# Two-layer hybrid transformer with gated FFNs, bidirectional mLSTM, Fourier and convolution mixing

A Trainium2 kernel in Tile, and a series of changes to it. Each change is traced through the code, then its result is given.

The kernel keeps 256 image tokens and 256 context tokens feature-major, as eight [128, 512] tiles `ys`, and takes them through two layers of FFN, mixer and FFN, the context tokens dropping out in the last mixer. Each weight chunk that `wchunk` fetches is loaded into a "raw" slot and split into F32R `hi` and `lo` parts by ScalarE and VectorE, and `mm3` sums three TensorE products per k-tile into a PSUM bank. Long-lived operands use 41 slots of tag "S", short-lived ones 13 slots of tag "A", and constants such as `pc` sit in the `bufs=1` pool `cst`. The start-up loop over `half` multiplies `wada` by the conditioning vector, adds the position table to `ys`, writes the first operand `U`, and prefetches the first FFN chunks into `ready`. Semaphore waits derived from each tile's reads and writes order the engines, and a slot is reused only after every access to its earlier tile.

## The inputs

The reference program's inputs, by name, type and shape:

~~~text
x: float32 [1, 256, 1024]
c: float32 [1, 1024]
ctx: float32 [1, 256, 1024]
c_ctx: float32 [1024]
w_ada: float32 [2, 1024, 9216]
b_ada: float32 [2, 9216]
ln_g: float32 [2, 3, 1024]
ln_b: float32 [2, 3, 1024]
ffn_w1: float32 [2, 2, 1024, 2816]
ffn_w3: float32 [2, 2, 1024, 2816]
ffn_w2: float32 [2, 2, 2816, 1024]
w_in: float32 [2, 1024, 10256]
b_gates: float32 [2, 16]
qk_conv_w: float32 [2, 5, 2048]
mh_norm_g: float32 [2, 1024]
dw_w: float32 [2, 31, 1024]
dw_b: float32 [2, 1024]
conv_norm_g: float32 [2, 1024]
conv_norm_b: float32 [2, 1024]
w_branch: float32 [2, 3, 1024, 1024]
w_out: float32 [2, 1024, 1024]
~~~

## The kernel

This version passes the check below.

~~~python
import math
from contextlib import ExitStack
import numpy as np
import concourse.bass as bass
from concourse import mybir
F32 = mybir.dt.float32
F32R = mybir.dt.float32r
AF = mybir.ActivationFunctionType
ALU = mybir.AluOpType
PSUM = bass.MemoryType.PSUM
L = 2
P = 128
D = 1024
KT = 8
TX = 256
NH = 4
DH = 256
FF = 2816
FT = 22
GROUPS = [range(0, 6), range(6, 14), range(14, 22)]
QKC = 5
DWC = 31
ALPHA = (2 * L) ** 0.25
EPS = 1e-5
GRID_W = 64
C_ADA = 0
C_LNG = 72
C_LNB = 96
C_QK = 120
C_MH = 200
C_DW = 208
C_DWB = 456
C_CNG = 464
C_CNB = 472
C_BG = 480
NPC = 481
T_Q, T_K, T_O, T_F, T_CV, T_CG, T_MG = 0, 8, 16, 24, 32, 40, 48
NST = 72
XR = slice(0, TX)
CR = slice(TX, 2 * TX)
def hybrid_kernel(tc, x, ctx, pos, cc, wada, pcol, w1, w3, w2a, w2b, wst, wv, wg, wbr, wout, dfc, dft, idn, out):
    nc = tc.nc
    es = ExitStack()
    cst = es.enter_context(tc.tile_pool(name="cst", bufs=1))
    wp = es.enter_context(tc.tile_pool(name="wp", bufs=4))
    sp = es.enter_context(tc.tile_pool(name="sp", bufs=1))
    sm = es.enter_context(tc.tile_pool(name="sm", bufs=1))
    mmp = es.enter_context(tc.tile_pool(name="mmp", bufs=4, space=PSUM))
    atp = es.enter_context(tc.tile_pool(name="atp", bufs=4, space=PSUM))
    drp = es.enter_context(tc.tile_pool(name="drp", bufs=1, space=bass.MemoryType.DRAM))
    cnt = [0]
    def nm(s):
        cnt[0] += 1
        return f"{s}_{cnt[0]}"
    def slot(name, w=512, dt=F32):
        return sp.tile([P, 516], dt, tag="S", bufs=NS, name=nm(name))[:, :w]
    def aslot(name, w=512, dt=F32):
        return sp.tile([P, 516], dt, tag="A", bufs=NA, name=nm(name))[:, :w]
    def own(name, bufs, w=512, full=512):
        return sp.tile([P, full], F32, tag=name, bufs=bufs, name=nm(name))[:, :w]
    def small(name, w, bufs=1):
        return sm.tile([P, w], F32, tag=name, bufs=bufs, name=nm(name))
    def bank(pool, name):
        return pool.tile([P, 512], F32, tag="ps", name=nm(name))
    act = nc.scalar.activation
    V = nc.vector
    PE = nc.tensor
    ident = cst.tile([P, P], F32, name="ident")
    nc.sync.dma_start(out=ident, in_=idn)
    sc = cst.tile([P, KT, 32], F32, name="sc")
    cct = cst.tile([P, KT, 2], F32, name="cct")
    nc.sync.dma_start(out=cct, in_=cc)
    pc = cst.tile([P, L, NPC], F32, name="pc")
    onem = cst.tile([P, P], F32, name="onem")
    nc.gpsimd.memset(onem, 1.0 / D)
    ones = cst.tile([P, TX], F32, name="ones")
    nc.gpsimd.memset(ones, 1.0)
    mhalf = cst.tile([P, 8], F32, name="mhalf")
    nc.gpsimd.memset(mhalf, -0.5)
    nc.gpsimd.memset(sc, 0.0)
    act(sc[:, :, 0:2], cct, AF.Silu)
    RT = cst.tile([P, 512], F32, name="RT")
    RM = cst.tile([P, 512], F32, name="RM")
    RMh = cst.tile([P, 512], F32R, name="RMh")
    RMl = cst.tile([P, 512], F32R, name="RMl")
    identr = cst.tile([P, P], F32R, name="identr")
    V.tensor_copy(identr, ident)
    me = cst.tile([P, 2], F32, name="me")
    nc.gpsimd.memset(RT, 0.0)
    nc.gpsimd.memset(RM, 0.0)
    nc.gpsimd.memset(me, 0.0)
    ada = [cst.tile([P, 9, 2, KT], F32, name=f"ada{l}") for l in range(L)]
    mod = [cst.tile([P, 3, 2, 2, KT], F32, name=f"mod{l}") for l in range(L)]
    lng = cst.tile([P, L, 2, 24], F32, name="lng")
    qkw = cst.tile([P, L, 80], F32, name="qkw")
    dww = cst.tile([P, L, 256], F32, name="dww")
    mhg = cst.tile([P, L, KT], F32, name="mhg")
    def col(l, c):
        return pc[:, l, c:c + 1]
    def prep_params():
        for l in range(L):
            V.tensor_scalar(lng[:, l, 0, :], pc[:, l, C_LNG:C_LNG + 24], ALPHA, None, op0=ALU.mult)
            V.tensor_scalar(lng[:, l, 1, :], pc[:, l, C_LNB:C_LNB + 24], ALPHA, None, op0=ALU.mult)
            V.tensor_copy(qkw[:, l, 0:40], pc[:, l, C_QK:C_QK + 40])
            V.tensor_scalar(qkw[:, l, 40:80], pc[:, l, C_QK + 40:C_QK + 80], DH ** -0.5, None, op0=ALU.mult)
            V.tensor_scalar(dww[:, l, 0:248], pc[:, l, C_DW:C_DW + 248], 0.5, None, op0=ALU.mult)
            V.tensor_scalar(mhg[:, l, :], pc[:, l, C_MH:C_MH + 8], 0.5, None, op0=ALU.mult)
    queue = []
    busy = [False]
    def bg(n):
        if busy[0]:
            return
        busy[0] = True
        while n > 0 and queue:
            try:
                next(queue[0])
                n -= 1
            except StopIteration:
                queue.pop(0)
        busy[0] = False
    def flush():
        while queue:
            bg(1)
    rate = [0.0]
    debt = [0.0]
    def tick():
        debt[0] += rate[0]
        n = int(debt[0])
        debt[0] -= n
        bg(n)
    def wchunk(src, w=1024):
        tick()
        with tc.high_priority(offset=PRE):
            raw = wp.tile([P, 1024], F32, tag="raw", bufs=NR, name=nm("raw"))[:, :w]
            nc.sync.dma_start(out=raw, in_=src)
            hi = wp.tile([P, 1024], F32R, tag="hi", bufs=NW, name=nm("whi"))[:, :w]
            lo = wp.tile([P, 1024], F32R, tag="lo", bufs=NW, name=nm("wlo"))[:, :w]
            act(hi, raw, AF.Copy)
            V.tensor_tensor(lo, raw, hi.bitcast(F32), op=ALU.subtract)
        return hi, lo
    def split_into(h, l, src):
        act(h, src, AF.Copy)
        V.tensor_tensor(l, src, h.bitcast(F32), op=ALU.subtract)
    def mm3(ps, W, X, ks, cs, first=True, last=True):
        n = len(ks)
        for i, kt in enumerate(ks):
            wh = W[0][:, i * P:(i + 1) * P]
            wl = W[1][:, i * P:(i + 1) * P]
            xh, xl = X[kt][0][:, cs], X[kt][1][:, cs]
            PE.matmul(ps, wh, xh, start=first and i == 0, stop=False)
            PE.matmul(ps, wh, xl, start=False, stop=False)
            PE.matmul(ps, wl, xh, start=False, stop=last and i == n - 1)
    def proj(tiles, X, nk, T, halves):
        parts = [XR, CR] if halves and T == 512 else [slice(0, T)]
        for r in parts:
            for ps, W, *x_only in tiles:
                if r == XR or not any(x_only):
                    mm3(ps[:, r], W, X, range(nk), r)
    def streams(T):
        return [(0, XR)] if T == TX else [(0, XR), (1, CR)]
    def ada_job(l, v):
        ps = bank(atp, "adaps")
        for kt in range(KT):
            raw = wp.tile([P, 1024], F32, tag="raw", bufs=NR, name=nm("araw"))
            nc.sync.dma_start(out=raw, in_=wada[l, kt * P:(kt + 1) * P, v * D:(v + 1) * D])
            for j in range(4):
                PE.matmul(ps[32 * j:32 * j + 32, 0:256], sc[:, kt, :], raw[:, 256 * j:256 * j + 256],
                          start=kt == 0, stop=kt == KT - 1)
            yield
        rows = own("adar", 1, 256, 256)
        act(rows, ps[:, 0:256], AF.Copy)
        pt = bank(atp, "adat")
        for hf in range(2):
            PE.transpose(pt[:, hf * P:(hf + 1) * P], rows[:, hf * P:(hf + 1) * P], ident)
        view = pt[:, 0:256].rearrange("p (hf j q) -> p j hf q", hf=2, j=4)
        for s in range(2):
            V.tensor_tensor(ada[l][:, v, s, :].rearrange("p (j hf) -> p j hf", hf=2), view[:, :, :, s],
                            pc[:, l, C_ADA + 8 * v:C_ADA + 8 * v + 8].rearrange("p (j hf) -> p j hf", hf=2),
                            op=ALU.add)
        sub, kind = divmod(v, 3)
        if kind == 2 and sub != 1:
            V.tensor_scalar(ada[l][:, v, :, :], ada[l][:, v, :, :], 0.5, None, op0=ALU.mult)
        if kind == 1:
            for s in range(2):
                sh, scl = ada[l][:, v - 1, s, :], ada[l][:, v, s, :]
                A, B = mod[l][:, sub, 0, s, :], mod[l][:, sub, 1, s, :]
                pl, ps_ = (l, sub - 1) if sub else (l - 1, 2)
                g = pc[:, pl, C_LNG + 8 * ps_:C_LNG + 8 * ps_ + 8]
                b = pc[:, pl, C_LNB + 8 * ps_:C_LNB + 8 * ps_ + 8]
                V.scalar_tensor_tensor(A, scl, 1.0, g, op0=ALU.add, op1=ALU.mult)
                V.scalar_tensor_tensor(B, scl, 1.0, b, op0=ALU.add, op1=ALU.mult)
                V.tensor_tensor(B, B, sh, op=ALU.add)
        yield
    def modcol(l, sub, which, s, dt):
        return mod[l][:, sub, which, s, dt:dt + 1]
    def gatecol(l, sub, s, dt):
        return ada[l][:, 3 * sub + 2, s, dt:dt + 1]
    class Norm:
        def __init__(self):
            self.acc = {}
        def add(self, s, y):
            if s not in self.acc:
                a = self.acc[s] = own("acc", 2)
                act(a[:, 256:512], y, AF.Square)
                V.tensor_copy(a[:, 0:256], y)
                return
            a = self.acc[s]
            q = own("sq", 2, 256, 256)
            act(q, y, AF.Square)
            V.tensor_tensor(a[:, 0:256], a[:, 0:256], y, op=ALU.add)
            V.tensor_tensor(a[:, 256:512], a[:, 256:512], q, op=ALU.add)
        def stats(self, s):
            ps = bank(atp, "lnps")
            PE.matmul(ps, onem, self.acc[s], start=True, stop=True)
            tr = own("lnT", 1)
            V.transpose(tr, ps)
            v = tr.rearrange("p (b j) -> p b j", j=32)
            red = small("lnred", 16, 2)
            V.tensor_tensor(red[:, 0:8], v[:, 0:8, 0], v[:, 0:8, 0], op=ALU.mult)
            V.scalar_tensor_tensor(red[:, 8:16], v[:, 8:16, 0], EPS, red[:, 0:8], op0=ALU.add, op1=ALU.subtract)
            rr = small("lnrr", 16, 2)
            nc.gpsimd.tensor_tensor(rr[:, 0:8], red[:, 8:16], mhalf, op=ALU.pow)
            V.scalar_tensor_tensor(rr[:, 8:16], v[:, 0:8, 0], -1.0, rr[:, 0:8], op0=ALU.mult, op1=ALU.mult)
            bc = own("lnbc", 2)
            V.transpose(bc.rearrange("p (b j) -> p b j", j=32), rr.unsqueeze(2).to_broadcast([P, 16, 32]))
            return bc
    def norm_tile(bc, y):
        V.tensor_tensor(y, y, bc[:, 0:256], op=ALU.mult)
        V.tensor_tensor(y, y, bc[:, 256:512], op=ALU.add)
    def new_operand(T):
        return [(slot("opH", T, F32R), slot("opL", T, F32R)) for _ in range(KT)]
    def modulate(src, U, dt, l, sub, s, r):
        u = own("u", 3, 256, 256)
        act(u, src, AF.Identity, scale=modcol(l, sub, 0, s, dt), bias=modcol(l, sub, 1, s, dt))
        split_into(U[dt][0][:, r], U[dt][1][:, r], u)
    def ln_close(bc, s, r, ys, nxt, U):
        for dt in range(KT):
            y = ys[dt][:, r]
            norm_tile(bc, y)
            modulate(y, U, dt, nxt[0], nxt[1], s, r)
    later = []
    def rescale(ys, l, j, T):
        for dt in range(KT):
            y = ys[dt][:, 0:T]
            act(y, y, AF.Identity, scale=lng[:, l, 0, 8 * j + dt:8 * j + dt + 1],
                bias=lng[:, l, 1, 8 * j + dt:8 * j + dt + 1])
    def run_later():
        while later:
            later.pop(0)()
    def ln_output(N, ys, l, j):
        bc = N.stats(0)
        hs = []
        for dt in range(KT):
            y = ys[dt][:, XR]
            norm_tile(bc, y)
            act(y, y, AF.Identity, scale=col(l, C_LNG + 8 * j + dt), bias=col(l, C_LNB + 8 * j + dt))
            if dt % 4 == 3:
                for tt in range(2):
                    ps = bank(atp, "outps")
                    for i in range(4):
                        PE.transpose(ps[:, i * P:(i + 1) * P], ys[dt - 3 + i][:, tt * P:(tt + 1) * P], ident)
                    o = aslot("outs")
                    act(o, ps, AF.Copy)
                    nc.sync.dma_start(out=out[tt * P:(tt + 1) * P, (dt - 3) * P:(dt + 1) * P], in_=o)
    def residual(ps, ys, dt, l, sub, s, r, psr):
        V.scalar_tensor_tensor(ys[dt][:, r], ps[:, psr], gatecol(l, sub, s, dt), ys[dt][:, r],
                               op0=ALU.mult, op1=ALU.add)
    def closing(srcs, ys, l, sub, T, get_chunk, X, ks, nxt, post):
        N = Norm()
        tail = TAIL if T == 512 else 0
        U = None
        for dt in range(KT - tail):
            ps = bank(mmp, "clo")
            mm3(ps[:, 0:T], get_chunk(dt), X, ks, slice(0, T))
            for s, r in streams(T):
                residual(ps, ys, dt, l, sub, s, r, r)
                N.add(s, ys[dt][:, r])
        bcs = {}
        if tail:
            W = {dt: get_chunk(dt) for dt in range(KT - tail, KT)}
            for s, r in streams(T):
                for dt in range(KT - tail, KT):
                    ps = bank(mmp, "clo")
                    mm3(ps[:, 0:256], W[dt], X, ks, r)
                    residual(ps, ys, dt, l, sub, s, r, slice(0, 256))
                    N.add(s, ys[dt][:, r])
                bcs[s] = N.stats(s)
        if nxt is None:
            ln_output(N, ys, l, sub)
            return None
        U = new_operand(T)
        for s, r in streams(T):
            ln_close(bcs[s] if s in bcs else N.stats(s), s, r, ys, nxt, U)
        later.append(lambda: rescale(ys, l, sub, T))
        return U
    def ffn(l, i, X, ys, T, nxt):
        sub = 2 * i
        G = {}
        def gated(fts, halves=False):
            tiles = []
            for ft in fts:
                for n, w in enumerate((w1, w3)):
                    W = ready[ft][n] if ft in ready else wchunk(w[l, i, ft])
                    tiles.append((bank(mmp, "ffps"), W))
                ready.pop(ft, None)
            proj(tiles, X, KT, T, halves)
            for n, ft in enumerate(fts):
                p1, p3 = tiles[2 * n][0], tiles[2 * n + 1][0]
                sg = aslot("sg", T)
                act(sg, p1[:, 0:T], AF.Silu)
                V.tensor_tensor(sg, p3[:, 0:T], sg, op=ALU.mult)
                G[ft] = (aslot("gh", T, F32R), slot("gl", T, F32R))
                split_into(G[ft][0], G[ft][1], sg)
        gated([0, 1], True)
        run_later()
        for ft in range(2, 7):
            gated([ft])
        for gi, grp in enumerate(GROUPS):
            def chunk(dt):
                if gi == 0:
                    return wchunk(w2a[l, i, dt], 768)
                return wchunk(w2b[l, i, gi - 1, dt])
            if gi == 2:
                U = closing(None, ys, l, sub, T, chunk, G, list(grp), nxt, None)
                break
            for dt in range(KT):
                ps = bank(mmp, "w2ps")
                mm3(ps[:, 0:T], chunk(dt), G, list(grp), slice(0, T))
                for s, r in streams(T):
                    residual(ps, ys, dt, l, sub, s, r, r)
            for ft in grp:
                del G[ft]
            for ft in range(grp[-1] + 2, min(grp[-1] + 10, FT)):
                gated([ft])
        return U
    def conv_taps(dst, src, wcols, n, T):
        dv = dst.rearrange("p (s t) -> p s t", t=TX)
        sv = src.rearrange("p (s t) -> p s t", t=TX)
        for j in range(n):
            o = j - n // 2
            if o == 0:
                continue
            a, b = max(0, -o), TX - max(0, o)
            V.scalar_tensor_tensor(dv[:, :, a:b], sv[:, :, a + o:b + o], wcols[:, j:j + 1], dv[:, :, a:b],
                                   op0=ALU.mult, op1=ALU.add)
            yield
    def mixer(l, X, ys, nxt):
        TQ = 512 if l == 0 else TX
        last = l == L - 1
        hs = drp.tile([KT, P, TQ], F32, name=f"hs{l}")
        cs = drp.tile([KT, P, TQ], F32, name=f"cs{l}")
        pg = bank(mmp, "gps")
        first = [(pg, wchunk(wg[l]))]
        early = {}
        for t in (T_K, T_K + 1, T_Q):
            early[t] = bank(mmp, "qk")
            first.append((early[t], wchunk(wst[l, t]), t == T_Q and last))
        proj(first, X, KT, 512, True)
        run_later()
        for dt in range(KT):
            nc.sync.dma_start(out=hs[dt], in_=ys[dt][:, 0:TQ])
        gs = aslot("gs")
        act(gs, pg, AF.Identity, bias=col(l, C_BG))
        lf = aslot("lf")
        mn = aslot("mn")
        act(lf, gs, AF.Abs)
        act(lf, lf, AF.Exp, scale=-1.0)
        act(lf, lf, AF.Ln, bias=ones[:, 0:1])
        V.tensor_scalar(mn, gs, 0.0, None, op0=ALU.min)
        V.tensor_tensor(lf, mn, lf, op=ALU.subtract)
        RF = aslot("RF")
        for s, r in ((1, CR), (0, XR)):
            for d in range(2):
                q = 64 * d
                def rev(ap):
                    return ap[:, ::-1] if d else ap
                V.tensor_tensor_scan(rev(RF[q:q + 4, r]), ones[q + 32:q + 36, :], rev(lf[q + 32:q + 36, r]), 0.0,
                                     op0=ALU.mult, op1=ALU.add)
                V.tensor_tensor(RT[q:q + 4, r], gs[q:q + 4, r], RF[q:q + 4, r], op=ALU.subtract)
                V.tensor_tensor_scan(rev(RM[q:q + 4, r]), rev(RT[q:q + 4, r]), rev(RT[q:q + 4, r]),
                                     0.0 if s else me[q:q + 4, 0:1], op0=ALU.max, op1=ALU.max)
                V.tensor_tensor(RT[q + 32:q + 36, r], RF[q:q + 4, r], RM[q:q + 4, r], op=ALU.add)
                if s:
                    e = r.start if d else r.stop - 1
                    V.tensor_tensor(me[q:q + 4, 0:1], RF[q:q + 4, e:e + 1], RM[q:q + 4, e:e + 1], op=ALU.add)
                    V.tensor_copy(me[q:q + 4, 1:2], RF[q:q + 4, e:e + 1])
        pt = bank(atp, "gt")
        for tt in range(4):
            PE.transpose(pt[:, tt * P:(tt + 1) * P], RT[:, tt * P:(tt + 1) * P], ident)
        pv = pt.rearrange("p (t d q) -> p t d q", t=4, d=2)
        acol = small("acol", 32).rearrange("p (t d h) -> p t d h", t=4, d=2)
        enm = small("enm", 32).rearrange("p (t d h) -> p t d h", t=4, d=2)
        V.tensor_copy(acol, pv[:, :, :, 0:4])
        act(enm, pv[:, :, :, 32:36], AF.Exp, scale=-1.0)
        split_into(RMh, RMl, RM)
        E = small("E", 8)
        idv = ident.rearrange("p (d q) -> p d q", d=2)[:, :, 0:4]
        V.tensor_scalar(E.rearrange("p (d h) -> p d h", d=2), idv, me[:, 1:2], None, op0=ALU.mult)
        pe = bank(atp, "pe")
        PE.matmul(pe[:, 0:8], ones[:, 0:P], E, start=True, stop=True)
        fend = small("fend", 8)
        V.tensor_copy(fend, pe[:, 0:8])
        actx = small("actx", 16).rearrange("p (t d h) -> p t d h", t=2, d=2)
        for t in range(2):
            V.tensor_tensor(actx[:, t], acol[:, 2 + t], fend.rearrange("p (d h) -> p d h", d=2), op=ALU.add)
        NC = Norm()
        def conv_job(dt):
            pcv = bank(mmp, "cv")
            proj([(pcv, wchunk(wst[l, T_CV + dt]))], X, KT, TQ, False)
            yield
            pcg = bank(mmp, "cg")
            proj([(pcg, wchunk(wst[l, T_CG + dt]))], X, KT, TQ, False)
            yield
            z = own("cz", 1, TQ)
            act(z, pcg[:, 0:TQ], AF.Tanh, scale=0.5)
            V.scalar_tensor_tensor(z, z, 1.0, pcv[:, 0:TQ], op0=ALU.add, op1=ALU.mult)
            y = own("cy", 1, TQ)
            wc = dww[:, l, 31 * dt:31 * dt + 31]
            act(y, z, AF.Identity, scale=wc[:, 15:16], bias=col(l, C_DWB + dt))
            for n, _ in enumerate(conv_taps(y, z, wc, DWC, TQ)):
                if n % 2:
                    yield
            for s, r in streams(TQ):
                NC.add(s, y[:, r])
            nc.sync.dma_start(out=cs[dt], in_=y)
            yield
        for dt in range(KT):
            queue.append(conv_job(dt))
        rate[0] = 136.0 / 60
        Ha = [slot("ha", TQ) for _ in range(KT)]
        Vt = {}
        def qk_tile(t, tile, T):
            if t + tile in early:
                ps = early.pop(t + tile)
            else:
                ps = bank(mmp, "qk")
                proj([(ps, wchunk(wst[l, t + tile]))], X, KT, T, False)
            o = slot("qk", T)
            w = qkw[:, l, 5 * (t + tile):5 * (t + tile) + 5]
            act(o, ps[:, 0:T], AF.Identity, scale=w[:, 2:3])
            for _ in conv_taps(o, ps[:, 0:T], w, QKC, T):
                pass
            return o
        def v_pair(hp):
            Ws = [wchunk(wv[l, hp, c]) for c in range(4)]
            for t0 in (0, 2):
                pss = [bank(mmp, "v") for _ in range(2)]
                for kt in range(KT):
                    wh, wl = (w[:, (kt % 2) * 512:(kt % 2) * 512 + 512] for w in Ws[kt // 2])
                    for ps, tt in zip(pss, (t0, t0 + 1)):
                        xh, xl = (a[:, tt * P:(tt + 1) * P] for a in X[kt])
                        PE.matmul(ps, xh, wh, start=kt == 0, stop=False)
                        PE.matmul(ps, xh, wl, start=False, stop=False)
                        PE.matmul(ps, xl, wh, start=False, stop=kt == KT - 1)
                for ps, tt in zip(pss, (t0, t0 + 1)):
                    v = slot("v", 516)
                    vv = v.rearrange("p (h e) -> p h e", h=2)
                    act(vv[:, :, 0:256], ps.rearrange("p (h e) -> p h e", h=2), AF.Copy)
                    V.tensor_scalar(vv[:, :, 256:258], vv[:, :, 0:2], 1.0, 1.0, op0=ALU.min, op1=ALU.max)
                    Vt[2 * hp, tt] = v[:, 0:257]
                    Vt[2 * hp + 1, tt] = v[:, 258:515]
        def attend(h, s, qT, kT, so):
            c0 = TX * s
            def scores(k0):
                ps = bank(atp, "pS")
                for st in range(2):
                    for kt in range(2):
                        PE.matmul(ps[:, st * 256:(st + 1) * 256], kT[kt][:, k0 + st * P:k0 + (st + 1) * P],
                                  qT[kt][:, c0:c0 + 256], start=kt == 0, stop=kt == 1)
                return ps
            pS = scores(c0)
            pC = scores(TX) if s == 0 else None
            lay = [[(0, 0, 256), (256, 128, 128)], [(0, 0, 128), (128, 0, 256)]]
            Pm, Pc = [], []
            for d in range(2):
                pb = bank(atp, "pb")
                pick = identr[:, 64 * d + h:64 * d + h + 1].to_broadcast([P, P])
                PE.matmul(pb[:, 0:256], pick, RMh[:, c0:c0 + 256], start=True, stop=False)
                PE.matmul(pb[:, 0:256], pick, RMl[:, c0:c0 + 256], start=False, stop=True)
                if s == 0:
                    w = aslot("pc")
                    for st in range(2):
                        act(w[:, st * 256:(st + 1) * 256], pb[:, 0:256], AF.Exp, scale=-1.0,
                            bias=actx[:, st, d, h:h + 1])
                    V.tensor_tensor(w, pC, w, op=ALU.mult)
                    Pc.append(w)
                pm = aslot("pm", 384)
                for st, (c, t, n) in enumerate(lay[d]):
                    act(pm[:, c:c + n], pb[:, t:t + n], AF.Exp, scale=-1.0, bias=acol[:, 2 * s + st, d, h:h + 1])
                    dc = c + (st * P - t)
                    sgn = -1 if d else 1
                    nc.gpsimd.affine_select(pm[:, dc:dc + P], pm[:, dc:dc + P], pattern=[[sgn, P]],
                                            compare_op=ALU.is_ge, fill=0.0, base=0, channel_multiplier=-sgn)
                    V.tensor_tensor(pm[:, c:c + n], pS[:, st * 256 + t:st * 256 + t + n], pm[:, c:c + n], op=ALU.mult)
                Pm.append(pm)
            hh = aslot("hh")
            for tt in range(2):
                ho = hh[:, tt * 256:(tt + 1) * 256]
                rc = small("rc", 2, 4)
                for d in range(2):
                    pn = bank(atp, "pn")
                    terms = []
                    for st, (c, t, n) in enumerate(lay[d]):
                        if t <= tt * P < t + n:
                            cc_ = c + tt * P - t
                            terms.append((Pm[d][:, cc_:cc_ + P], Vt[h, 2 * s + st]))
                    if s == 0:
                        for st in range(2):
                            terms.append((Pc[d][:, st * 256 + tt * P:st * 256 + (tt + 1) * P], Vt[h, 2 + st]))
                    for n, (a, b) in enumerate(terms):
                        PE.matmul(pn[:, 0:257], a, b, start=n == 0, stop=n == len(terms) - 1)
                    act(rc[:, d:d + 1], pn[:, 256:257], AF.Abs)
                    V.tensor_scalar(rc[:, d:d + 1], rc[:, d:d + 1], enm[:, 2 * s + tt, d, h:h + 1], None, op0=ALU.max)
                    V.reciprocal(rc[:, d:d + 1], rc[:, d:d + 1])
                    if d == 0:
                        act(ho, pn[:, 0:256], AF.Copy, scale=rc[:, 0:1])
                    else:
                        V.scalar_tensor_tensor(ho, pn[:, 0:256], rc[:, 1:2], ho, op0=ALU.mult, op1=ALU.add)
                st6 = small("st6", 6, 4)
                mv = small("mv", 2, 4)
                V.bn_stats(st6, ho)
                V.bn_aggr(mv, st6)
                rs = small("rs", 2, 4)
                V.tensor_scalar(rs[:, 0:1], mv[:, 1:2], EPS, None, op0=ALU.add)
                nc.gpsimd.tensor_tensor(rs[:, 1:2], rs[:, 0:1], mhalf[:, 0:1], op=ALU.pow)
                V.tensor_scalar(ho, ho, mv[:, 0:1], rs[:, 1:2], op0=ALU.subtract, op1=ALU.mult)
            pT = bank(atp, "pT")
            for vt in range(2):
                for tt in range(2):
                    PE.transpose(pT[:, vt * 256 + tt * P:vt * 256 + tt * P + P],
                                 hh[:, tt * 256 + vt * P:tt * 256 + vt * P + P], ident)
            for vt in range(2):
                V.tensor_tensor(Ha[2 * h + vt][:, c0:c0 + 256], pT[:, vt * 256:(vt + 1) * 256],
                                so[vt][:, c0:c0 + 256], op=ALU.mult)
        for h in range(NH):
            kT = [qk_tile(T_K, 2 * h + i, 512) for i in range(2)]
            if h % 2 == 0:
                v_pair(h // 2)
            qT = [qk_tile(T_Q, 2 * h + i, TQ) for i in range(2)]
            so = []
            for i in range(2):
                dt = 2 * h + i
                ps = bank(mmp, "o")
                proj([(ps, wchunk(wst[l, T_O + dt]))], X, KT, TQ, False)
                o = slot("so", TQ)
                act(o, ps[:, 0:TQ], AF.Tanh, scale=0.5)
                act(o, o, AF.Identity, scale=mhg[:, l, dt:dt + 1], bias=mhg[:, l, dt:dt + 1])
                so.append(o)
            for s, r in reversed(streams(TQ)):
                attend(h, s, qT, kT, so)
        merged = [None] * KT
        def branch(b, H):
            for dt in range(KT):
                pm_ = bank(mmp, "mg")
                proj([(pm_, wchunk(wst[l, T_MG + 8 * b + dt]))], X, KT, TQ, False)
                th = aslot("th", TQ)
                act(th, pm_[:, 0:TQ], AF.Tanh, scale=0.5)
                pb_ = bank(mmp, "br")
                proj([(pb_, wchunk(wbr[l, b, dt]))], H, KT, TQ, False)
                if b == 0:
                    merged[dt] = slot("mrg", TQ)
                    V.scalar_tensor_tensor(merged[dt], th, 1.0, pb_[:, 0:TQ], op0=ALU.add, op1=ALU.mult)
                else:
                    V.scalar_tensor_tensor(th, th, 1.0, pb_[:, 0:TQ], op0=ALU.add, op1=ALU.mult)
                    V.tensor_tensor(merged[dt], merged[dt], th, op=ALU.add)
        def operand_of(src):
            U = []
            for dt in range(KT):
                U.append((slot("opH", TQ, F32R), slot("opL", TQ, F32R)))
                split_into(U[dt][0], U[dt][1], src[dt])
            return U
        branch(0, operand_of(Ha))
        del Ha
        def table(src, w):
            raw = aslot("tabr", w)
            nc.sync.dma_start(out=raw, in_=src)
            t = (aslot("tabh", w, F32R), aslot("tabl", w, F32R))
            split_into(t[0], t[1], raw)
            return t
        chan = table(dfc, 512)
        time = [table(dft[:, k, :], 516) for k in range(2)]
        cosr = aslot("cosr")
        nc.sync.dma_start(out=cosr.rearrange("p (k t) -> p k t", k=2), in_=dft[:, :, 0:TX])
        mid = aslot("mid")
        nc.gpsimd.memset(mid, 0.0)
        Hb = [None] * KT
        for g in range(4):
            fT = []
            for i in range(2):
                ps = bank(mmp, "f")
                proj([(ps, wchunk(wst[l, T_F + 2 * g + i]))], X, KT, TQ, False)
                f = (aslot("fh", TQ, F32R), aslot("fl", TQ, F32R))
                split_into(f[0], f[1], ps[:, 0:TQ])
                fT.append(f)
            Hb[g] = (slot("opH", TQ, F32R), slot("opL", TQ, F32R))
            Hb[4 + g] = (slot("opH", TQ, F32R), slot("opL", TQ, F32R))
            for s, r in streams(TQ):
                pq = []
                ps = bank(atp, "pq")
                for tt in range(2):
                    o = ps[:, tt * 256:(tt + 1) * 256]
                    for ct in range(2):
                        fh, fl = (a[:, s * TX + tt * P:s * TX + (tt + 1) * P] for a in fT[ct])
                        ch, cl = (a[:, ct * 256:(ct + 1) * 256] for a in chan)
                        PE.matmul(o, fh, ch, start=ct == 0, stop=False)
                        PE.matmul(o, fh, cl, start=False, stop=False)
                        PE.matmul(o, fl, ch, start=False, stop=ct == 1)
                for tt in range(2):
                    o = ps[:, tt * 256:(tt + 1) * 256]
                    t = aslot("pq", 512, F32R)
                    hi, lo = t[:, 0:256], t[:, 256:512]
                    V.tensor_copy(mid[:, (2 * s + tt) * P + 32 * g:(2 * s + tt) * P + 32 * g + 1], o[:, P:P + 1])
                    act(hi[:, 0:P], o[:, 0:P], AF.Copy)
                    act(hi[:, P:256], o[:, P:256], AF.Copy, scale=-1.0)
                    V.tensor_tensor(lo[:, 0:P], o[:, 0:P], hi[:, 0:P].bitcast(F32), op=ALU.subtract)
                    V.scalar_tensor_tensor(lo[:, P:256], o[:, P:256], -1.0, hi[:, P:256].bitcast(F32),
                                           op0=ALU.mult, op1=ALU.subtract)
                    z = t.bitcast(F32).rearrange("p (a b) -> p a b", a=2)[:, :, P:P + 1]
                    nc.gpsimd.memset(z, 0.0)
                    pq.append((hi, lo))
                ps = bank(atp, "hb")[:, 0:TX + 2]
                n = 0
                for tt in range(2):
                    for part in range(2):
                        ph, pl = (a[:, part * P:(part + 1) * P] for a in pq[tt])
                        ch, cl = (a[:, part * 258:(part + 1) * 258] for a in time[tt])
                        PE.matmul(ps, ph, ch, start=n == 0, stop=False)
                        PE.matmul(ps, ph, cl, start=False, stop=False)
                        PE.matmul(ps, pl, ch, start=False, stop=n == 3)
                        n += 1
                fwd, bwd = ps[:, 0:TX], ps[:, 1:TX + 1][:, ::-1]
                split_into(Hb[g][0][:, r], Hb[g][1][:, r], fwd)
                split_into(Hb[4 + g][0][:, r], Hb[4 + g][1][:, r], bwd)
        ps = bank(atp, "mid")
        for s, r in streams(TQ):
            for tt in range(2):
                PE.matmul(ps[:, r], mid[:, (2 * s + tt) * P:(2 * s + tt + 1) * P], cosr[:, tt * 256:(tt + 1) * 256],
                          start=tt == 0, stop=tt == 1)
        rows = (aslot("midh", TQ, F32R), aslot("midl", TQ, F32R))
        split_into(rows[0], rows[1], ps[:, 0:TQ])
        for g in range(4):
            for part in range(2):
                nc.sync.dma_start(out=Hb[4 + g][part][0:1, :].bitcast(F32),
                                  in_=rows[part][32 * g:32 * g + 1, :].bitcast(F32))
        branch(1, Hb)
        del Hb
        flush()
        rate[0] = 0.0
        bcs = [NC.stats(s) for s, r in streams(TQ)]
        Hc = []
        for dt in range(KT):
            y = aslot("cn", TQ)
            nc.sync.dma_start(out=y, in_=cs[dt])
            for s, r in streams(TQ):
                norm_tile(bcs[s], y[:, r])
            act(y, y, AF.Silu, scale=col(l, C_CNG + dt), bias=col(l, C_CNB + dt))
            hc = (slot("opH", TQ, F32R), slot("opL", TQ, F32R))
            split_into(hc[0], hc[1], y)
            Hc.append(hc)
        branch(2, Hc)
        del Hc
        M = []
        ys = []
        for dt in range(KT):
            m = (slot("opH", TQ, F32R), slot("opL", TQ, F32R))
            act(m[0], merged[dt], AF.Copy, scale=0.5)
            V.scalar_tensor_tensor(m[1], merged[dt], 0.5, m[0].bitcast(F32), op0=ALU.mult, op1=ALU.subtract)
            M.append(m)
            merged[dt] = None
            y = slot("y", TQ)
            nc.sync.dma_start(out=y, in_=hs[dt])
            ys.append(y)
        U = closing(None, ys, l, 1, TQ, lambda dt: wchunk(wout[l, dt]), M, range(KT), nxt, None)
        return U, ys
    U = new_operand(512)
    ys = [slot("y") for _ in range(KT)]
    ready = {}
    for half in range(2):
        ps = bank(atp, "adaps")
        for kt in range(KT):
            raw = wp.tile([P, 1024], F32, tag="raw", bufs=NR, name=nm("araw"))
            nc.sync.dma_start(out=raw.rearrange("p (v c) -> p v c", v=2),
                              in_=wada[0, kt * P:(kt + 1) * P, 0:2 * D].rearrange("k (v c) -> k v c", v=2)
                              [:, :, 512 * half:512 * half + 512])
            for j in range(4):
                PE.matmul(ps[32 * j:32 * j + 32, 0:256], sc[:, kt, :], raw[:, 256 * j:256 * j + 256],
                          start=kt == 0, stop=kt == KT - 1)
        if half == 0:
            nc.sync.dma_start(out=pc, in_=pcol)
        k4 = slice(4 * half, 4 * half + 4)
        dts = range(4 * half, 4 * half + 4)
        for dt in dts:
            nc.sync.dma_start(out=ys[dt][:, XR], in_=x[:, dt, :])
            nc.sync.dma_start(out=ys[dt][:, CR], in_=ctx[:, dt, :])
            p = own("sq", 2, 256, 256)
            nc.sync.dma_start(out=p, in_=pos[:, dt, :])
            V.tensor_tensor(ys[dt][:, XR], ys[dt][:, XR], p, op=ALU.add)
        rows = own("adar", 1, 256, 256)
        act(rows, ps[:, 0:256], AF.Copy)
        pt = bank(atp, "adat")
        for hf in range(2):
            PE.transpose(pt[:, hf * P:(hf + 1) * P], rows[:, hf * P:(hf + 1) * P], ident)
        view = pt[:, 0:256].rearrange("p (hf v j q) -> p v j hf q", hf=2, v=2, j=2)
        for v in range(2):
            bias = pc[:, 0, C_ADA + 8 * v + 4 * half:C_ADA + 8 * v + 4 * half + 4]
            for s in range(2):
                V.tensor_tensor(ada[0][:, v, s, k4].rearrange("p (j hf) -> p j hf", hf=2), view[:, v, :, :, s],
                                bias.rearrange("p (j hf) -> p j hf", hf=2), op=ALU.add)
        for s in range(2):
            V.tensor_scalar(mod[0][:, 0, 0, s, k4], ada[0][:, 1, s, k4], 1.0, None, op0=ALU.add)
            V.tensor_copy(mod[0][:, 0, 1, s, k4], ada[0][:, 0, s, k4])
        for dt in dts:
            for s, r in streams(512):
                modulate(ys[dt][:, r], U, dt, 0, 0, s, r)
        ready[half] = [wchunk(w[0, 0, half]) for w in (w1, w3)]
    for dt in range(KT):
        act(ys[dt], ys[dt], AF.Copy, scale=ALPHA)
    prep_params()
    queue.extend(ada_job(0, v) for v in range(2, 9))
    rate[0] = 1.0
    U = ffn(0, 0, U, ys, 512, (0, 1))
    flush()
    rate[0] = 0.0
    U, ys = mixer(0, U, ys, (0, 2))
    queue.extend(ada_job(1, v) for v in range(9))
    rate[0] = 1.25
    U = ffn(0, 1, U, ys, 512, (1, 0))
    flush()
    U = ffn(1, 0, U, ys, 512, (1, 1))
    U, ys = mixer(1, U, ys, (1, 2))
    ffn(1, 1, U, ys, TX, None)
    es.close()
NS = 41
NA = 13
NR = 4
NW = 5
PRE = 200
HP = 300
TAIL = 4
def _tiles(w, cols):
    *lead, K, M = w.shape
    n = len(lead)
    a = w.reshape(*lead, K // P, P, M // cols, cols)
    a = a.transpose(*range(n), n + 2, n + 1, n, n + 3)
    return np.ascontiguousarray(a).reshape(*lead, M // cols, P, K // P * cols)
def _cols(a):
    *lead, K = a.shape
    a = a.reshape(*lead, K // P, P)
    return np.moveaxis(a, -1, 0)
def _sincos(rows, cols, d):
    quarter = d // 4
    f = np.float32
    omega = f(1.0) / (f(10000.0) ** (np.arange(quarter, dtype=f) / f(quarter)))
    r = np.arange(rows, dtype=f)[:, None] * omega
    c = np.arange(cols, dtype=f)[:, None] * omega
    re = np.concatenate([np.sin(r), np.cos(r)], axis=-1)
    ce = np.concatenate([np.sin(c), np.cos(c)], axis=-1)
    emb = np.concatenate([np.broadcast_to(re[:, None, :], (rows, cols, d // 2)),
                          np.broadcast_to(ce[None, :, :], (rows, cols, d // 2))], axis=-1)
    return emb.reshape(rows * cols, d).astype(f)
def _feature_major(a):
    return np.ascontiguousarray(a.T.reshape(KT, P, -1).transpose(1, 0, 2))
def layout(i):
    i = {k: np.asarray(v) for k, v in i.items()}
    a = {}
    a["x"] = _feature_major(i["x"][0])
    a["ctx"] = _feature_major(i["ctx"][0])
    a["pos"] = _feature_major(_sincos(TX // GRID_W, GRID_W, D))
    a["cc"] = np.ascontiguousarray(np.stack([_cols(i["c"][0]), _cols(i["c_ctx"])], axis=-1))
    a["wada"] = np.ascontiguousarray(i["w_ada"])
    pc = np.zeros((P, L, NPC), np.float32)
    pc[:, :, C_ADA:C_ADA + 72] = _cols(i["b_ada"])
    pc[:, :, C_LNG:C_LNG + 24] = _cols(i["ln_g"]).reshape(P, L, 24)
    pc[:, :, C_LNB:C_LNB + 24] = _cols(i["ln_b"]).reshape(P, L, 24)
    pc[:, :, C_QK:C_QK + 80] = _cols(i["qk_conv_w"]).transpose(0, 1, 3, 2).reshape(P, L, 80)
    pc[:, :, C_MH:C_MH + 8] = _cols(i["mh_norm_g"])
    pc[:, :, C_DW:C_DW + 248] = _cols(i["dw_w"]).transpose(0, 1, 3, 2).reshape(P, L, 248)
    pc[:, :, C_DWB:C_DWB + 8] = _cols(i["dw_b"])
    pc[:, :, C_CNG:C_CNG + 8] = _cols(i["conv_norm_g"])
    pc[:, :, C_CNB:C_CNB + 8] = _cols(i["conv_norm_b"])
    g = np.zeros((L, D, P), np.float32)
    for n in range(4):
        pc[32 * n:32 * n + 4, :, C_BG] = i["b_gates"][:, 4 * n:4 * n + 4].T
        g[:, :, 32 * n:32 * n + 4] = i["w_in"][:, :, 3 * D + 4 * n:3 * D + 4 * n + 4]
    a["pcol"] = pc
    a["w1"] = _tiles(i["ffn_w1"], P)
    a["w3"] = _tiles(i["ffn_w3"], P)
    w2 = i["ffn_w2"]
    a["w2a"] = _tiles(w2[:, :, 0:6 * P], P)
    a["w2b"] = np.ascontiguousarray(_tiles(w2[:, :, 6 * P:].reshape(L, 2, 2, 8 * P, D), P))
    w_in = i["w_in"]
    o = 3 * D + 16
    keep = [w_in[:, :, 0:2 * D], w_in[:, :, o:]]
    a["wst"] = np.concatenate([_tiles(w, P) for w in keep], axis=1)
    v = w_in[:, :, 2 * D:3 * D].reshape(L, 4, 2, P, 2, 512)
    a["wv"] = np.ascontiguousarray(v.transpose(0, 4, 1, 3, 2, 5)).reshape(L, 2, 4, P, 1024)
    a["wg"] = _tiles(g, P)[:, 0]
    k = np.arange(P)
    own = np.concatenate([256 * q + k for q in range(4)] + [256 * q + np.where(k, 256 - k, P) for q in range(4)])
    wb = np.array(i["w_branch"])
    wb[:, 1] = wb[:, 1, own]
    a["wbr"] = _tiles(wb, P)
    a["wout"] = _tiles(i["w_out"], P)
    n = np.arange(TX)
    ang = 2 * math.pi * ((n[:, None] * n[None, :]) % TX) / TX
    cos, sin = (f(ang).astype(np.float32) / np.float32(16) for f in (np.cos, np.sin))
    a["dfc"] = np.concatenate([cos[:, 0:P + 1], sin[:, 1:P]], axis=1).reshape(2, P, 256).transpose(1, 0, 2).reshape(P, 512)
    tab = np.concatenate([cos, cos[:, 0:2], sin, sin[:, 0:2]], axis=1)
    a["dft"] = tab.reshape(2, P, 516).transpose(1, 0, 2)
    a["idn"] = np.eye(P, dtype=np.float32)
    return {k: np.ascontiguousarray(v) for k, v in a.items()}
NAMES = ["x", "ctx", "pos", "cc", "wada", "pcol", "w1", "w3", "w2a", "w2b", "wst", "wv", "wg", "wbr", "wout", "dfc",
         "dft", "idn"]
def kernel(**inputs):
    import concourse.bacc as bacc
    from concourse.bass_utils import run_bass_kernel_spmd
    from concourse.tile import TileContext
    arrays = {f"in_{k}_dram": v for k, v in layout(inputs).items()}
    nc = bacc.Bacc("TRN2", target_bir_lowering=False, num_devices=1)
    aps = []
    for k in NAMES:
        v = arrays[f"in_{k}_dram"]
        aps.append(nc.dram_tensor(f"in_{k}_dram", v.shape, mybir.dt.from_np(v.dtype), kind="ExternalInput").ap())
    o = nc.dram_tensor("out_0_dram", (TX, D), F32, kind="ExternalOutput").ap()
    with TileContext(nc) as tc:
        hybrid_kernel(tc, *aps, o)
    r = run_bass_kernel_spmd(nc, [arrays], core_ids=[0])
    return r.results[0]["out_0_dram"].reshape(1, TX, D)
~~~

## The check

Each version is built for the chip and then run in the instruction-level simulator with its race detector on. The run must end, and the outputs must be finite and agree with the reference within bounds. A version can fail by a data race (a PSUM bank conflict among them), a semaphore race, a deadlock, NaN or inf, wrong values, a read of memory that it has not written, or a refusal by the build. The simulator fills memory that was never written with NaN and refuses most reads of bytes that still belong to an earlier tile. Tile gives a tile its slot at its first write; tiles of one tag take their slots in the order in which the code first writes them, while other ready work may be reordered; a deadlock over slots is found when the kernel is built.

## Change 1, to the kernel above

~~~diff
--- before.py
+++ after.py
@@ -71,6 +71,7 @@
     cct = cst.tile([P, KT, 2], F32, name="cct")
     nc.sync.dma_start(out=cct, in_=cc)
     pc = cst.tile([P, L, NPC], F32, name="pc")
+    pw = aslot("pw", 272).rearrange("p (k c) -> p k c", k=4)
     onem = cst.tile([P, P], F32, name="onem")
     nc.gpsimd.memset(onem, 1.0 / D)
     ones = cst.tile([P, TX], F32, name="ones")
@@ -311,7 +312,7 @@
                 V.tensor_tensor(sg, p3[:, 0:T], sg, op=ALU.mult)
                 G[ft] = (aslot("gh", T, F32R), slot("gl", T, F32R))
                 split_into(G[ft][0], G[ft][1], sg)
-        gated([0, 1], True)
+        gated([0, 1], not ready)
         run_later()
         for ft in range(2, 7):
             gated([ft])
@@ -677,6 +678,8 @@
     ready = {}
     for half in range(2):
         ps = bank(atp, "adaps")
+        k4 = slice(4 * half, 4 * half + 4)
+        dts = range(4 * half, 4 * half + 4)
         for kt in range(KT):
             raw = wp.tile([P, 1024], F32, tag="raw", bufs=NR, name=nm("araw"))
             nc.sync.dma_start(out=raw.rearrange("p (v c) -> p v c", v=2),
@@ -685,16 +688,18 @@
             for j in range(4):
                 PE.matmul(ps[32 * j:32 * j + 32, 0:256], sc[:, kt, :], raw[:, 256 * j:256 * j + 256],
                           start=kt == 0, stop=kt == KT - 1)
-        if half == 0:
-            nc.sync.dma_start(out=pc, in_=pcol)
-        k4 = slice(4 * half, 4 * half + 4)
-        dts = range(4 * half, 4 * half + 4)
-        for dt in dts:
-            nc.sync.dma_start(out=ys[dt][:, XR], in_=x[:, dt, :])
-            nc.sync.dma_start(out=ys[dt][:, CR], in_=ctx[:, dt, :])
-            p = own("sq", 2, 256, 256)
-            nc.sync.dma_start(out=p, in_=pos[:, dt, :])
-            V.tensor_tensor(ys[dt][:, XR], ys[dt][:, XR], p, op=ALU.add)
+            if half == 0 and kt == 0:
+                nc.sync.dma_start(out=pw, in_=pos)
+                nc.sync.dma_start(out=pc, in_=pcol)
+            if kt % 2:
+                dt = 4 * half + kt // 2
+                nc.sync.dma_start(out=ys[dt][:, XR], in_=x[:, dt, :])
+                nc.sync.dma_start(out=ys[dt][:, CR], in_=ctx[:, dt, :])
+                yv = ys[dt][:, XR].rearrange("p (r c) -> p r c", c=GRID_W)
+                pv = pw[:, dt, 0:4].unsqueeze(2) if half == 0 else pw[:, dt - 4, 4:4 + GRID_W].unsqueeze(1)
+                V.tensor_tensor(yv, yv, pv.to_broadcast([P, 4, GRID_W]), op=ALU.add)
+            if half == 1 and kt in (3, 7):
+                ready[1].append(wchunk((w1, w3)[kt // 4][0, 0, 1]))
         rows = own("adar", 1, 256, 256)
         act(rows, ps[:, 0:256], AF.Copy)
         pt = bank(atp, "adat")
@@ -712,7 +717,9 @@
         for dt in dts:
             for s, r in streams(512):
                 modulate(ys[dt][:, r], U, dt, 0, 0, s, r)
-        ready[half] = [wchunk(w[0, 0, half]) for w in (w1, w3)]
+        if half == 0:
+            ready[0] = [wchunk(w[0, 0, 0]) for w in (w1, w3)]
+            ready[1] = []
     for dt in range(KT):
         act(ys[dt], ys[dt], AF.Copy, scale=ALPHA)
     prep_params()
@@ -755,9 +762,7 @@
     c = np.arange(cols, dtype=f)[:, None] * omega
     re = np.concatenate([np.sin(r), np.cos(r)], axis=-1)
     ce = np.concatenate([np.sin(c), np.cos(c)], axis=-1)
-    emb = np.concatenate([np.broadcast_to(re[:, None, :], (rows, cols, d // 2)),
-                          np.broadcast_to(ce[None, :, :], (rows, cols, d // 2))], axis=-1)
-    return emb.reshape(rows * cols, d).astype(f)
+    return np.concatenate([re.T.reshape(4, P, rows), ce.T.reshape(4, P, cols)], axis=2).transpose(1, 0, 2).astype(f)
 def _feature_major(a):
     return np.ascontiguousarray(a.T.reshape(KT, P, -1).transpose(1, 0, 2))
 def layout(i):
@@ -765,7 +770,7 @@
     a = {}
     a["x"] = _feature_major(i["x"][0])
     a["ctx"] = _feature_major(i["ctx"][0])
-    a["pos"] = _feature_major(_sincos(TX // GRID_W, GRID_W, D))
+    a["pos"] = _sincos(TX // GRID_W, GRID_W, D)
     a["cc"] = np.ascontiguousarray(np.stack([_cols(i["c"][0]), _cols(i["c_ctx"])], axis=-1))
     a["wada"] = np.ascontiguousarray(i["w_ada"])
     pc = np.zeros((P, L, NPC), np.float32)
~~~

The change loads the position table as compact row and column factors in `pw`, broadcast into `ys`, interleaves loads of `ys` and `ready[1]` with the `wada` loop, and passes `not ready` to `gated`. Two things are to be checked: whether `pw` keeps its slot of tag "A" from its load until its last read, and whether `_sincos` puts each factor where the broadcast of each `dt` reads it.

`pw` is the first tile of tag "A" to be written, by `nc.sync.dma_start(out=pw, in_=pos)` at `kt == 0` of half 0. Eight adds read it, at `kt` 1, 3, 5 and 7 of each half, each a read after that write. The next tile of tag "A" in code order is `sg` in `gated`, after both halves. `NA` gives 13 slots and a slot is released only after every access, so `pw` keeps its slot through `dt` 7.

`re.T` is 512 × 4 and `ce.T` is 512 × 64. After the reshape, join and transpose, element [p, k, c] is the row factor of feature 128k + p for c below 4, and the column factor of feature 512 + 128k + p for c from 4 to 67. Half 0 reads `pw[:, dt, 0:4]` for features 0–511, spread over 64 columns; half 1 reads `pw[:, dt - 4, 4:4 + GRID_W]` for features 512–1023, spread over 4 rows. Token 64r + c receives row r and column c.

`ready` holds four chunks against `NW` = 5, and `pc` is loaded before `bias` reads it. One pass over 512 columns sums the same 24 products per column.

Verdict: it passes the check.

Result: the version passed the check.

## Change 2, on top of change 1

~~~diff
--- before.py
+++ after.py
@@ -71,7 +71,7 @@
     cct = cst.tile([P, KT, 2], F32, name="cct")
     nc.sync.dma_start(out=cct, in_=cc)
     pc = cst.tile([P, L, NPC], F32, name="pc")
-    pw = aslot("pw", 272).rearrange("p (k c) -> p k c", k=4)
+    pw = cst.tile([P, 4, 4 + GRID_W], F32, name="pw")
     onem = cst.tile([P, P], F32, name="onem")
     nc.gpsimd.memset(onem, 1.0 / D)
     ones = cst.tile([P, TX], F32, name="ones")
@@ -688,9 +688,6 @@
             for j in range(4):
                 PE.matmul(ps[32 * j:32 * j + 32, 0:256], sc[:, kt, :], raw[:, 256 * j:256 * j + 256],
                           start=kt == 0, stop=kt == KT - 1)
-            if half == 0 and kt == 0:
-                nc.sync.dma_start(out=pw, in_=pos)
-                nc.sync.dma_start(out=pc, in_=pcol)
             if kt % 2:
                 dt = 4 * half + kt // 2
                 nc.sync.dma_start(out=ys[dt][:, XR], in_=x[:, dt, :])
@@ -698,6 +695,9 @@
                 yv = ys[dt][:, XR].rearrange("p (r c) -> p r c", c=GRID_W)
                 pv = pw[:, dt, 0:4].unsqueeze(2) if half == 0 else pw[:, dt - 4, 4:4 + GRID_W].unsqueeze(1)
                 V.tensor_tensor(yv, yv, pv.to_broadcast([P, 4, GRID_W]), op=ALU.add)
+            if half == 0 and kt == 1:
+                nc.sync.dma_start(out=pw, in_=pos)
+                nc.sync.dma_start(out=pc, in_=pcol)
             if half == 1 and kt in (3, 7):
                 ready[1].append(wchunk((w1, w3)[kt // 4][0, 0, 1]))
         rows = own("adar", 1, 256, 256)
~~~

The change takes `pw` from the `cst` pool instead of tag "A" and places the loads of `pw` and `pc` at `kt == 1`, after the position add. Two things are to be checked: whether the enlarged `cst` pool still fits in SBUF beside the other pools, and whether every read of `pw` and `pc` comes after the load that fills it.

`cst` is entered first, then `wp`, `sp` and `sm`. With tiles padded to 32 bytes per partition, `cst` takes 20,832 bytes in the version it starts from. `wp` holds 4 + 5 + 5 slots of 4,096 bytes, or 57,344. `sp` holds 41 + 13 slots of 2,080 bytes plus 20,480 bytes of `own` tiles, or 132,800. The Trainium skill's page "SBUF — State Buffer" leaves 208 KiB per partition after the descriptor scratch, which is 212,992 bytes.

`pw` adds 4 × 68 floats, 1,088 bytes, to `cst`, and tag "A" still has its 13 slots, so nothing is given back. The first three pools reach 212,064 bytes and leave at most 928. The eleven tags of `sm` need 1,152, so `sm` cannot be placed.

The order of loads is a second fault. At `kt == 1` the add for `dt` 0 reads `pw[:, 0, 0:4]`, and the only load of `pw` comes after it. `pc` is safe, since `bias` reads it after the loop. Pools are placed during the build, before any instruction runs, so the lack of space is met first.

Verdict: the build refuses it.

Result: the version was refused by the build.

~~~text
ValueError: Not enough space for pool "sm" with 1.125 kb per partition, max_allocated=0 in MemoryType.SB. There was 0.75 kb per partition left
  Pool allocated at kernel.py:47
  line 831, in kernel: hybrid_kernel(tc, *aps, o)
  line 739, in hybrid_kernel: es.close()
~~~

## Change 3, on top of change 1

~~~diff
--- before.py
+++ after.py
@@ -71,7 +71,7 @@
     cct = cst.tile([P, KT, 2], F32, name="cct")
     nc.sync.dma_start(out=cct, in_=cc)
     pc = cst.tile([P, L, NPC], F32, name="pc")
-    pw = aslot("pw", 272).rearrange("p (k c) -> p k c", k=4)
+    pw = cst.tile([P, 4, 4 + GRID_W], F32, name="pw")
     onem = cst.tile([P, P], F32, name="onem")
     nc.gpsimd.memset(onem, 1.0 / D)
     ones = cst.tile([P, TX], F32, name="ones")
@@ -698,6 +698,9 @@
                 yv = ys[dt][:, XR].rearrange("p (r c) -> p r c", c=GRID_W)
                 pv = pw[:, dt, 0:4].unsqueeze(2) if half == 0 else pw[:, dt - 4, 4:4 + GRID_W].unsqueeze(1)
                 V.tensor_tensor(yv, yv, pv.to_broadcast([P, 4, GRID_W]), op=ALU.add)
+            if half == 0 and kt == 1:
+                nc.sync.dma_start(out=pw, in_=pos)
+                nc.sync.dma_start(out=pc, in_=pcol)
             if half == 1 and kt in (3, 7):
                 ready[1].append(wchunk((w1, w3)[kt // 4][0, 0, 1]))
         rows = own("adar", 1, 256, 256)
~~~

The change takes `pw` from the `cst` pool instead of tag "A" and adds a second load of `pw` and `pc` at `kt == 1`, keeping the one at `kt == 0`. Two things are to be checked: whether the second loads are ordered against the reads of `pw` and `pc` around them, and whether the enlarged `cst` pool still fits in SBUF.

At `kt == 0` of half 0 the DMAs fill `pw` and `pc`, and at `kt == 1` the add for `dt` 0 reads `pw[:, 0, 0:4]`. The second load of `pw` follows that add, so it is a write after a read and waits for it. The adds at `kt` 3, 5 and 7 and those of half 1 read after that write. `pc` has no reader inside the loop; its second load is a write after a write, and `bias` reads it later. Both loads bring the same bytes, so this place holds.

Per partition, with tiles padded to 32 bytes, `cst` takes 20,832 bytes in the version it starts from, and `pw` adds 4 × 68 × 4 = 1,088, which makes 21,920. `wp` takes 14 slots of 4,096, or 57,344. `sp` takes 54 slots of 2,080 and 20,480 of `own` tiles, or 132,800; `NA` is unchanged. These sum to 212,064 of the 212,992 bytes (208 KiB) that the descriptor scratch leaves. At most 928 bytes remain, while the tags of `sm`, the last SBUF pool entered, need 1,152. The build cannot place `sm`.

Verdict: the build refuses it.

Result: the version was refused by the build.

~~~text
ValueError: Not enough space for pool "sm" with 1.125 kb per partition, max_allocated=0 in MemoryType.SB. There was 0.75 kb per partition left
  Pool allocated at kernel.py:47
  line 834, in kernel: hybrid_kernel(tc, *aps, o)
  line 742, in hybrid_kernel: es.close()
~~~

## Change 4, on top of change 1

~~~diff
--- before.py
+++ after.py
@@ -312,7 +312,7 @@
                 V.tensor_tensor(sg, p3[:, 0:T], sg, op=ALU.mult)
                 G[ft] = (aslot("gh", T, F32R), slot("gl", T, F32R))
                 split_into(G[ft][0], G[ft][1], sg)
-        gated([0, 1], not ready)
+        gated([0, 1], True)
         run_later()
         for ft in range(2, 7):
             gated([ft])
~~~

The change passes `True` instead of `not ready` to the first `gated` call, so every 512-column FFN projects its first two tiles in two column halves. Two things are to be checked: whether the `ready` chunks keep their "hi" and "lo" slots through both passes, and whether the `start` of the `CR` pass leaves the finished `XR` sums in the same bank intact.

`ready[0]` and `ready[1]` hold two chunks each, which is four of the `NW` = 5 slots of "hi" and of "lo". With `True` and `T` = 512, `proj` takes `parts = [XR, CR]`, and each part runs `mm3` over all four tiles, so each chunk is read in both passes. A slot is released only after every access to its tile. The two chunks of `gated([2])` come next: one takes the fifth slot, and the other waits for a chunk whose last reader is in the `CR` pass. That pass needs only `U`, the four chunks and the banks that the `XR` pass took, all written by earlier code, so no circle forms. Later FFNs fetch four chunks before `proj`, which also fit.

For each bank the `XR` pass issues 24 matmuls into columns 0–255, the last with `stop`, before the `CR` pass issues its first. By the Trainium skill's page "PSUM — Partial Sum Buffer", that first matmul clears the `has_written` bits of the whole bank but no data. No later matmul adds to columns 0–255, so their sums stay. Columns 256–511 start by overwriting and then accumulate. The `Silu` reads all 512 columns afterwards.

Verdict: it passes the check.

Result: the version passed the check.

## Change 5, to the kernel above

~~~diff
--- before.py
+++ after.py
@@ -311,7 +311,7 @@
                 V.tensor_tensor(sg, p3[:, 0:T], sg, op=ALU.mult)
                 G[ft] = (aslot("gh", T, F32R), slot("gl", T, F32R))
                 split_into(G[ft][0], G[ft][1], sg)
-        gated([0, 1], True)
+        gated([0, 1], not ready)
         run_later()
         for ft in range(2, 7):
             gated([ft])
~~~

The change passes `not ready` instead of `True` to the first `gated` call, so an FFN that starts with prefetched chunks projects all columns in one pass. Two things are to be checked: whether `not ready` is evaluated before `ready.pop` and is true for the later FFNs, and whether one pass over `slice(0, T)` gives `ps` the sums of the two halves.

The argument `not ready` is evaluated when `gated([0, 1], not ready)` is called. Before the first FFN the `half` loop has stored keys 0 and 1 in `ready`, so the argument is `False`. Only inside `gated` does `ready.pop(ft, None)` remove a key, after its two chunks have been put in `tiles`. Both keys are gone when that loop ends and nothing adds one again. In `ffn(0, 1, ...)` and `ffn(1, 0, ...)` the argument is therefore `True`; in `ffn(1, 1, ...)` `T` is 256 and `proj` ignores it.

With `False`, `parts` is `[slice(0, 512)]`, and `mm3` issues 24 matmuls of 512 columns into a [128, 512] F32 bank, exactly 2 KiB. The first has `start`, so every column overwrites once and then accumulates 23 products, in the same k order as in a pass over 256 columns. Columns do not mix in a matmul. `modulate` has written both `XR` and `CR` of all eight operands, and none of those writes waits for the FFN. The four chunks occupy four of `NW` = 5 slots and the four tiles use the four banks of `mmp`.

Verdict: it passes the check.

Result: the version passed the check.

## Change 6, on top of change 1

~~~diff
--- before.py
+++ after.py
@@ -688,9 +688,6 @@
             for j in range(4):
                 PE.matmul(ps[32 * j:32 * j + 32, 0:256], sc[:, kt, :], raw[:, 256 * j:256 * j + 256],
                           start=kt == 0, stop=kt == KT - 1)
-            if half == 0 and kt == 0:
-                nc.sync.dma_start(out=pw, in_=pos)
-                nc.sync.dma_start(out=pc, in_=pcol)
             if kt % 2:
                 dt = 4 * half + kt // 2
                 nc.sync.dma_start(out=ys[dt][:, XR], in_=x[:, dt, :])
@@ -698,6 +695,9 @@
                 yv = ys[dt][:, XR].rearrange("p (r c) -> p r c", c=GRID_W)
                 pv = pw[:, dt, 0:4].unsqueeze(2) if half == 0 else pw[:, dt - 4, 4:4 + GRID_W].unsqueeze(1)
                 V.tensor_tensor(yv, yv, pv.to_broadcast([P, 4, GRID_W]), op=ALU.add)
+            if half == 0 and kt == 1:
+                nc.sync.dma_start(out=pw, in_=pos)
+                nc.sync.dma_start(out=pc, in_=pcol)
             if half == 1 and kt in (3, 7):
                 ready[1].append(wchunk((w1, w3)[kt // 4][0, 0, 1]))
         rows = own("adar", 1, 256, 256)
~~~

The change moves the loads of `pw` and `pc` from `kt == 0` to `kt == 1`, after the position add of that iteration. Two things are to be checked: whether each add into `ys` reads a `pw` that its load has already filled, and whether `pc` is loaded before the first read of its columns.

In half 0 the body at `kt` 0 no longer touches `pw`. At `kt` 1 the `kt % 2` branch sets `dt` to 0, issues the `x` and `ctx` loads, and forms `pv` from `pw[:, dt, 0:4]`. `V.tensor_tensor(yv, yv, pv.to_broadcast([P, 4, GRID_W]), op=ALU.add)` then reads it. The only write of `pw`, `nc.sync.dma_start(out=pw, in_=pos)`, stands after this add in the same iteration.

The order of accesses is thus one read, then the write. A later write is held behind an earlier read of the same bytes; it cannot supply that read. `pw` is also the first tile of tag "A", and nothing before the add writes that tag. The add for `dt` 0 takes its four row factors from bytes that no instruction has filled.

`pc` holds: its load at `kt` 1 comes before the loop ends, and its first reader is the add using `bias`, after the `rows` transposes. The adds of `dt` 1 to 7 also follow the load of `pw`. The first add alone reads unwritten memory, and the run stops there.

Verdict: it reads memory that it has not written, or goes out of bounds.

Result: the version read memory that it had not written, or went out of bounds.

~~~text
RuntimeError: Attempt to read data for sbuf tensor pw_1_81 (id: 10) accessed memory that's uninitialized
~~~
